# A change to a kernel

A Trainium2 kernel in raw Bass. Each change is traced through the code before it is run; then its result is given, and at the end why.

## The inputs

From the reference program:

~~~python
D_MODEL = 1024
BATCH = 1
SEQ = 256
DEPTH = 1
N_HEADS_A = 8
HEAD_DIM = 64
N_KV_GROUPS = 2
Q_PER_GROUP = N_HEADS_A // N_KV_GROUPS
D_ATTN = N_HEADS_A * HEAD_DIM
D_KV = N_KV_GROUPS * HEAD_DIM
CMP_BLOCK = 32
CMP_STRIDE = 16
CMP_HIDDEN = 256
SLC_BLOCK = 64
N_SELECT = 16
N_LOCAL = 2
WINDOW = 512
Q_CHUNK = 128
ATTN_SCALE = HEAD_DIM ** -0.5
NEG = -1e30
FORCE_SCORE = 1e4
D_RNN = D_MODEL
N_RNN_BLOCKS = 16
RNN_BLOCK = D_RNN // N_RNN_BLOCKS
CONV_WIDTH = 4
LRU_C = 8.0
D_FF = 4 * D_MODEL
EPS = 1e-6
IN_SIZES = (D_ATTN, D_KV, D_KV, D_KV, D_KV, D_KV, D_KV, N_HEADS_A * 3, D_RNN, D_RNN, D_MODEL, D_MODEL)
IN_SPLITS = tuple(int(v) for v in np.cumsum(IN_SIZES)[:-1])
D_IN = int(sum(IN_SIZES))
DEPTH_2 = 2
Q_BLOCK = 128
RMS_EPS = 1e-6
NEG_INF = -1e30
A_HEADS = 8
A_LATENT = 256
IDX_HEADS = 8
IDX_DIM = 64
TOPK_MAX = 256
B_HEADS = 4
C_HEADS = 16
REL_BUCKETS = 32
REL_MAX_DIST = 128
REL_HEADS = A_HEADS + B_HEADS
PEER_HEADS = 8
PEER_QDIM = 256
PEER_NKEYS = 128
def setup_inputs(seed=0):
    out = dict(first_inputs(seed))
    for name, value in second_inputs(seed + 1).items():
        if name != "x":
            out[name + "_2"] = value
    return out
def setup_inputs(seed=0):
    import zlib
    import numpy as np
    out = dict(_drawn_inputs(seed))
    spreads = {}
    factors = {'norm1_w': 4.917,
     'cmp_pos_k': 8.0,
     'cmp_pos_v': 2.999,
     'conv_b': 3.28,
     'lru_b_a': 8.0,
     'lru_b_i': 8.0,
     'norm2_w': 2.669,
     'norm_mix_2': 5.18,
     'norm_ffn_2': 4.563,
     'norm_final_2': 2.794,
     'a_kv_norm_2': 8.0,
     'b_lambda_2': 2.811,
     'b_subln_2': 8.0}
    for name, (base, spread) in spreads.items():
        noise = np.random.default_rng([zlib.crc32(name.encode()), seed]).standard_normal(out[name].shape)
        drawn = base * np.exp(spread * noise) if base else spread * noise
        out[name] = __import__('jax').numpy.asarray(drawn.astype(out[name].dtype))
    for name, factor in factors.items():
        out[name] = (out[name] * factor).astype(out[name].dtype)
    return out
~~~

## The kernel

This version passes the check below. Parts that the changes do not touch are left out, as marked.

~~~python
import math
from contextlib import ExitStack
import concourse.bass as bass
from concourse import mybir
F32 = mybir.dt.float32
U32 = mybir.dt.uint32
ACT = mybir.ActivationFunctionType
ALU = mybir.AluOpType
AX = mybir.AxisListType
P = 128
S = 256
NT = S // P
D = 1024
KC = D // P
WRING = 4
ARING = 4
GRING = 16
ROUND = 8
NEG = -1e30
EPS = 1e-6
NCMP = 15
NKEYS = 128
# ... lines 23 to 28 stand in the diff
          ("uprnn", 8, 8), ("out", 8, 8), ("mlp1", 32, 32), ("mlp2", 32, 8), ("ein", 12, 12),
          ("ein2", 12, 12), ("ukv", 2, 6), ("eout0", 8, 8), ("pq00a", 8, 8), ("pq00b", 8, 8), ("eout1", 8, 8), ("pq01a", 8, 8), ("pq01b", 8, 8),
          ("oin0", 25, 25), ("oout0", 8, 8), ("pq10a", 8, 8), ("pq10b", 8, 8), ("oin1", 25, 25), ("oout1", 8, 8),
          ("pq11a", 8, 8), ("pq11b", 8, 8)]
UNIT0, OUT0 = {}, {}
_u, _o = 0, 0
for _n, _a, _b in STREAM:
# ... lines 36 to 38 left out
N_OUT = {n: b for n, _, b in STREAM}
ZQ, ZKC, ZVC, ZKS, ZVS, ZKW, ZVW, ZG, ZXR, ZGR, ZGA, ZGB = 0, 4, 6, 8, 9, 10, 11, 12, 13, 21, 29, 37
EQA, ECKV, EQI, EKI, EWI, EQB, EKB, EVB = 0, 4, 6, 10, 11, 12, 16, 20
OQ, OK, OV, OF = 0, 8, 16, 24
VEC = {}
_c = 0
for _n, _w in [("norm1", 8), ("norm2", 8), ("final1", 8), ("conv_w", 32), ("conv_b", 8), ("b_a", 8),
               ("b_i", 8), ("lam", 8), ("c", 8), ("ada_b", 96), ("mix", 16), ("ffn", 16), ("final2", 8),
               ("kvn", 2), ("subln", 1), ("bf", 1), ("pos_k", 16), ("pos_v", 16), ("blam", 4),
               ("rel", 12)]:
# ... lines 49 to 51 left out
CON = {}
_c = 0
for _n, _w in [("ident", 128), ("mean", 128), ("mean128", 128), ("ones", 128), ("causal", 256),
               ("cmask", 32), ("cbias", 32), ("iota", 16), ("ind", 16), ("flip", 128), ("buckets", 384)]:
# ... lines 56 to 97 stand in the diff
        def sb(name, shape, dt=F32):
            return ctx.enter_context(nc.sbuf_tensor(name, shape, dt))
# ... lines 100 to 104 left out
        X = sb("X", [P, KC * S])
        N = sb("N", [P, KC * S])
        Z = sb("Z", [P, 45 * S])
        W = sb("W", [P, GRING * D])
        AT = sb("AT", [P, KC * S])
        vec = sb("vec", [P, NVEC])
        con = sb("con", [P, NCON])
        wsm = sb("wsm", [P, 896])
# ... lines 113 to 121 left out
        PT = sb("PT", [P, 2, 512])
# ... lines 123 to 131 left out
        tiny = sb("tiny", [P, 64])
# ... lines 133 to 135 left out
        gate = crow[:, 3 * S:3 * S + NT * SLOTS]
        psL = ps("psL", [P, 4, 512])
        psS = ps("psS", [P, 2, 512])
# ... lines 139 to 144 left out
        def C(name, w, parts=P, a=0):
            return con[0:parts, CON[name] + a:CON[name] + a + w]
# ... lines 147 to 150 left out
        def toks(t, u, T, parts=slice(0, P), w=P):
            return t[parts, u * S + T * P:u * S + T * P + w]
# ... lines 153 to 159 left out
        def query(l, T, hp):
            if l == 0:
                return Z[:, 4 * S + hp * P:4 * S + (hp + 1) * P]
            return toks(Z, (OQ if hp < 8 else OV) + hp % 8, T)
        def scratch(l, T):
            if l == 0 and T == 0:
                return Z[:, 33 * S:41 * S], [Z[:, u * S:(u + 1) * S] for u in (41, 42, 43, 20, 21, 22, 23)]
# ... lines 167 to 172 stand in the diff
        diag = [C("flip", P, a=i * P) for i in range(4)]
        pacc = psL[:, 2:4, :]
# ... lines 175 to 179 left out
        unit_done, out_taken = sem("unit_done"), sem("out_taken")
# ... lines 181 to 206 left out
        key_scores, key_taken, best_in, gexp = (
            sem(n) for n in ("key_scores", "key_taken", "best_in", "gexp"))
        idx_ready = sem("idx_ready")
        row_landed = [sem(f"row_landed{j}") for j in range(GRING)]
        row_dve, row_pe, act_ready, w_ready = (sem(n) for n in ("row_dve", "row_pe", "act_ready", "w_ready"))
# ... lines 212 to 238 left out
        def spread(n, j, of):
            return n * (j + 1) // of - n * j // of
# ... lines 241 to 249 left out
        for T in range(NT):
# ... lines 251 to 259 left out
        for T in range(NT):
# ... lines 261 to 273 left out
        for T in range(NT):
            for j in range(8):
                jobs.append(dict(kind="forget", T=T, rows=[slice(0, 64), slice(64, 128)],
                                 q=[OQ + j] * 2, k=[OK + j] * 2, bias=[causal(T)] * 2, fac=[None, None],
                                 v=[lambda kt, j=j: VT[:, kt * 1024 + j * P:kt * 1024 + (j + 1) * P]] * 2,
                                 slot=[0, 1], cmp=None, head=[2 * j, 2 * j + 1],
                                 outs=[(0, slice(0, 64), j), (1, slice(64, 128), j)]))
        for n, jb in enumerate(jobs):
# ... lines 282 to 289 stand in the diff
        @block.sync
        def _(sp):
            sp.dma_start(vec[:], vecs).then_inc(vec_in, 16)
            sp.dma_start(con[:], cons).then_inc(con_in, 16)
# ... lines 294 to 315 left out
            sp.dma_start(out, N[:]).then_inc(stored, 16)
            sp.wait_ge(stored, 16)
        @block.gpsimd
        def _(pool):
# ... lines 320 to 327 left out
                ada_load(j, 0)
            with pool.Fori(1, 96 // ARING) as i:
# ... lines 330 to 339 stand in the diff
                slot, at = SLOT[n], t % NT * SLOTS + i
                pool.indirect_dma_start(
                    W[:, slot * D:(slot + 1) * D], None, experts_u if kind == "u" else experts_v,
                    bass.IndirectOffsetOnAxis(ap=idx[:, at:at + 1], axis=0)
                ).then_inc(row_landed[slot], 16)
        @block.tensor
        def _(pe):
            def mm(o, l, r, first=True, last=True):
                return pe.matmul(o, l, r, start=first, stop=last)
            stream = {"tile": None}
            turns = [0]
            def begin(t):
                stream.update(tile=t, done=0, place=0)
            def rows(n):
                t = stream["tile"]
                if t is None:
                    return
                stream["done"] = min(stream["done"] + n, NROUND)
                upto = PER if stream["done"] == NROUND else max(stream["done"] * ROUND - BEHIND, 0)
                for p in range(stream["place"], upto):
                    who, count = FREED[t * PER + p]
# ... lines 361 to 367 stand in the diff
                    pe.wait_ge(row_landed[slot], LANDED[t * PER + p])
                    for b in range(2):
                        m = mm(pacc[:, b, :], diag[(count - 1) % 4],
                               W[:, slot * D + b * 512:slot * D + (b + 1) * 512], first, last)
                    m.then_inc(row_pe, 1)
                stream["place"] = max(stream["place"], upto)
            def project(name, rhs, cols=S):
                if OUT0[name]:
                    pe.wait_ge(out_taken, OUT0[name])
                def unit(j, i):
                    w = weights_at(pe, name, j, i)
                    if not (isinstance(i, int) and OUT0[name] + i * 8 + j < 4):
                        pe.wait_ge(out_taken, OUT0[name] + i * 8 + j - 3)
                    for k in range(KC):
# ... lines 382 to 390 stand in the diff
                    if j == 1 and turns[0]:
                        pe.wait_ge(turn_taken, turns[0])
                    for k in range(KC):
                        m = mm(beside[j % 2][:, 0:P], w[:, k * P:(k + 1) * P], rhs(k), k == 0, k == KC - 1)
                    m.then_inc(unit_done, 1)
                    rows(after(j))
            def in2_unit(u):
                name, at = in2_at(u)
                w = weights_at(pe, name, at)
                if u < 2:
                    pe.wait_ge(out_taken, OUT0["in2a"])
                else:
                    last, at = in2_at(u - 2)
                    pe.wait_ge(out_taken, OUT0[last] + at + 1)
# ... lines 405 to 413 left out
            def attention(kind):
                js = JOBS[kind]
                if kind in ("even1", "odd0", "odd1"):
                    pe.wait_ge(key_taken, {"even1": 4, "odd0": 8, "odd1": 12}[kind])
                def scores(jb):
# ... lines 419 to 424 left out
                    for m in range(2):
                        r = jb["rows"][m]
                        o = score(kind, n, m, w)
                        last = mm(o, toks(Z, jb["q"][m], T, r), toks(Z, jb["k"][m], 0, r, w),
                                  True, jb["kind"] != "forget")
                        if jb["kind"] == "forget":
                            h = jb["head"][m]
                            last = mm(o, N[r, h * P:(h + 1) * P], toks(Z, OF, 0, r, w), False, True)
                    last.then_inc(scores_ready, 1)
                def turn_maps(jb):
# ... lines 435 to 438 left out
                    at = 0
                    for m in range(2):
                        for kt in range(T + 1):
                            last = pe.transpose(psT[:, at * P:(at + 1) * P],
# ... lines 443 to 445 left out
                def values(jb):
# ... lines 447 to 450 left out
                    for slot in sorted(set(jb["slot"])):
                        parts = [(m, kt) for m in range(2) if jb["slot"][m] == slot for kt in range(T + 1)]
                        o = psO[:, slot * P:(slot + 1) * P]
                        for a, (m, kt) in enumerate(parts):
                            at = m * (T + 1) + kt
                            last = mm(o, jb["v"][m](kt), PT[:, n % 2, at * P:(at + 1) * P], a == 0,
                                      a == len(parts) - 1 and jb["cmp"] is None)
                        if jb["cmp"] is not None:
                            c = jb["cmp"]
                            last = mm(o, VTc[0:NCMP, 0:P], W[0:NCMP, 6144 + c * P:6144 + (c + 1) * P],
# ... lines 461 to 473 left out
            def turn(pairs, tile=psT):
                if turns[0]:
                    pe.wait_ge(turn_taken, turns[0])
                for o, src in pairs:
                    last = pe.transpose(o, src, ident)
# ... lines 479 to 594 left out
            def ein2_unit(u):
                w = weights_at(pe, "ein2", u)
                pe.wait_ge(out_taken, OUT0["ein2"] + u - 3)
# ... lines 598 to 607 left out
            for T in range(NT):
                for h in range(8):
# ... lines 610 to 613 left out
                    mm(psS[:, n % 2, 0:keys_of(T)], toks(Z, EQI + h // 2, T, r),
                       toks(Z, EKI, 0, r, keys_of(T))).then_inc(li_ready, 1)
                    if n + 2 < N_OUT["ein2"]:
                        ein2_unit(n + 2)
            pe.wait_ge(out_taken, OUT0["ein2"] + 12)
# ... lines 619 to 628 left out
            for kt in range(NT):
                pe.wait_ge(out_taken, OUT0["ukv"] + kt + 1)
# ... lines 631 to 634 left out
            pe.wait_ge(out_taken, OUT0["ukv"] + 6)
# ... lines 636 to 638 left out
            def even(T):
# ... lines 640 to 642 left out
                mm(psO[:, 0:512], C("mean128", P), N[:, 0:512]).then_inc(od_ss, 1)
                pe.wait_ge(od_ready, T + 1)
                project_beside(f"eout{T}", lambda k: toks(AT, k, T), lambda j: j % 4 == 0, lambda j: 0)
                peer(0, T, NORM[f"even{T}"])
            def peer(l, T, norm):
# ... lines 648 to 672 stand in the diff
                    turn([(psT[:, a * P:(a + 1) * P], acc[T][:, (q * 4 + a) * P:(q * 4 + a + 1) * P])
                          for a in range(4)])
            def odd(T):
# ... lines 676 to 681 left out
                pe.wait_ge(out_taken, OUT0[f"oin{T}"] + 25)
# ... lines 683 to 701 left out
        def _(dve):
            steps = [0]
            def link(ins):
                steps[0] += 1
                ins.then_inc(dve_step, 1)
                dve.wait_ge(dve_step, steps[0])
            def stt(o, a, s, b, op0, op1):
                return dve.scalar_tensor_tensor(out=o, in0=a, scalar=s, in1=b, op0=op0, op1=op1)
            def ts(o, a, s1, s2, op0, op1=None):
                return dve.tensor_scalar(o, a, s1, s2, op0) if op1 is None else dve.tensor_scalar(o, a, s1, s2, op0, op1)
            def tt(o, a, b, op):
                return dve.tensor_tensor(o, a, b, op)
# ... lines 714 to 720 left out
            def beside_nsa(a):
# ... lines 722 to 724 left out
                if 0 <= k < KC:
                    dve.wait_ge(out_taken, OUT0["in2b"] + 4)
# ... lines 727 to 734 left out
            stream = {"tile": None}
            def begin(t):
                stream.update(tile=t, done=0)
            def rows(n):
                t = stream["tile"]
                if t is None:
                    return
# ... lines 742 to 753 stand in the diff
                                g_ = gate[:, at:at + CHUNK]
                                tt(g_, g_, dots[:, at:at + CHUNK], ALU.mult).then_inc(w_ready, 1)
                        if kind == "v" and i % CHUNK == 0:
                            dve.wait_ge(w_ready, t * (SLOTS // CHUNK) + i // CHUNK + 1)
                        if who != "dve":
                            continue
                        dve.wait_ge(row_landed[slot], LANDED[t * PER + p])
                        if kind == "u":
                            if i == 0:
                                dve.wait_ge(h_held, t + 1)
                            dve.scalar_tensor_tensor(out=row, in0=row, scalar=1.0, in1=hps, op0=ALU.mult, op1=ALU.mult,
                                                     accum_out=dots[:, col:col + 1]).then_inc(row_dve, 1)
                        elif stream.get("acc") != t:
                            ts(acc[T], row, gate[:, col:col + 1], None, ALU.mult).then_inc(row_dve, 1)
                            stream.update(acc=t, last=count)
                        else:
                            dve.wait_ge(row_dve, stream["last"])
                            stt(acc[T], row, gate[:, col:col + 1], acc[T], ALU.mult, ALU.add).then_inc(row_dve, 1)
                            stream["last"] = count
                    stream["done"] = r + 1
            def rows_end():
                t = stream["tile"]
                if t is None:
# ... lines 777 to 783 stand in the diff
                for o in range(8):
                    if o % 4 == 0:
                        rows(1)
                    dve.wait_ge(unit_done, UNIT0[name] + o + 1)
                    p = psL[:, o % 4, 0:S] if T is None else beside[o % 2][:, 0:P]
                    x = chunk(X, o) if T is None else toks(X, o, T)
                    if gcol is None:
                        tt(x, p, x, ALU.add).then_inc(out_taken, 1)
                    else:
                        stt(x, p, mod[:, gcol + o:gcol + o + 1], x, ALU.mult, ALU.add).then_inc(out_taken, 1)
                dve.wait_ge(out_taken, OUT0[name] + 8)
            def norm(n, wcol, shift=None, dst=None, T=None):
                dst = N if dst is None else dst
                w = S if T is None else P
                def part(t, k):
# ... lines 799 to 801 left out
                dve.reciprocal(var[:, 0:w], var[:, 0:w]).then_inc(rv_ready, 1)
# ... lines 803 to 812 left out
            def attention(kind):
                js = JOBS[kind]
                def front(jb):
# ... lines 816 to 831 left out
                    ts(mx[:, b, 2:4], mx[:, b, 0:2], -1.0, None, ALU.mult).then_inc(smax_ready, 1)
# ... lines 833 to 950 left out
            ts(tiny[:, 48:56], tiny[:, 32:40], -8.0, None, ALU.mult).then_inc(lru_dve, 1)
            dve.wait_ge(lru_act, 2)
            link(tt(Wt[1][:], Wt[3][:], Wt[3][:], ALU.mult))
            stt(Wt[2][:], Wt[1][:], 1.0, Wt[2][:], ALU.add, ALU.mult).then_inc(lru_dve, 1)
# ... lines 955 to 961 left out
            tt(Wt[1][:], Wt[1][:], zu(ZGR, 8), ALU.mult).then_inc(lru_dve, 1)
            dve.wait_ge(sig_ready, 1)
            for o in range(8):
# ... lines 965 to 968 left out
                tt(chunk(N, o), psL[:, o % 4, 0:S], zu(ZGA + o), ALU.mult).then_inc(out_taken, 1)
            for o in range(8):
                dve.wait_ge(unit_done, UNIT0["uprnn"] + o + 1)
                link(tt(zu(ZGB + o), psL[:, o % 4, 0:S], zu(ZGB + o), ALU.mult))
                tt(chunk(N, o), chunk(N, o), zu(ZGB + o), ALU.add).then_inc(out_taken, 1)
            residual("out")
            norm(1, lambda k: V("norm2", k))
            def square_and_ada(j, i):
                dve.wait_ge(vec_in, 16)
                dve.wait_ge(out_taken, OUT0["mlp1"] + i * 8 + j + 1)
                z = Z[:, bass.ds(i * 8 * S + j * S, S)]
                tt(z, z, z, ALU.mult).then_inc(hsq_ready, 1)
# ... lines 981 to 983 left out
            for o in range(8):
                dve.wait_ge(unit_done, UNIT0["mlp2"] + 4 * o + 4)
                tt(chunk(X, o), psL[:, o % 2, 0:S], chunk(X, o), ALU.add).then_inc(out_taken, 1)
            dve.wait_ge(out_taken, OUT0["mlp2"] + 8)
# ... lines 988 to 991 left out
            for l in range(2):
                for a, wname in enumerate(("mix", "ffn")):
                    o = (2 * l + a) * KC
                    m = stt(amul[:, o:o + KC], mod[:, l * 48 + a * 24 + 8:l * 48 + a * 24 + 16], 1.0,
                            V(wname, l * 8, l * 8 + 8), ALU.add, ALU.mult)
            link(m)
# ... lines 998 to 1003 stand in the diff
            ts(wi[:], psT[:, 0:2 * P].rearrange("p (t c) -> p t c", t=2)[:, :, 0:8], 8.0 ** -0.5, None, ALU.mult
               ).then_inc(turn_taken, 1)
            dve.wait_ge(lam_exp, 1)
            link(tt(tiny[:, 59:60], tiny[:, 57:58], tiny[:, 56:57], ALU.subtract))
            link(ts(tiny[:, 60:61], tiny[:, 59:60], -LAM_INIT, None, ALU.add))
            dve.wait_ge(ckv_ss, 1)
            link(ts(var[:, 0:S], psO[:, 0:S], 4.0, EPS, ALU.mult, ALU.add))
            dve.reciprocal(var[:, 0:S], var[:, 0:S]).then_inc(rv_ready, 1)
# ... lines 1012 to 1015 left out
            def select(T):
                s = sel[T][:, 0:keys_of(T)]
                for r in range(8):
                    link(dve.max(out=m8[:, T, :], in_=s))
                    link(dve.match_replace(out=s, in_to_replace=m8[:, T, :], in_values=s, imm_value=-3e38))
                link(ts(s, s, -2e38, NEG, ALU.is_gt, ALU.mult))
# ... lines 1022 to 1045 left out
            for kt in range(NT):
                if kt == 0:
                    dve.wait_ge(h_ready, 18)
                else:
                    dve.wait_ge(unit_done, UNIT0["ukv"] + 2)
# ... lines 1051 to 1058 stand in the diff
                dve.reciprocal(rstd[:, 0:512], var[:, 0:512]).then_inc(od_rv, 1)
                dve.wait_ge(od_rstd, T + 1)
                o = tile_of(AT, 4, 4, T)
                link(stt(o, o, V("subln"), rstd[:, 0:512].rearrange("p (c s) -> p c s", c=4), ALU.mult, ALU.mult))
                ts(o, o, 1.0 - LAM_INIT, None, ALU.mult).then_inc(od_ready, 1)
                residual(f"eout{T}", 16, T)
                peer(0, T, NORM[f"even{T}"])
            def peer(l, T, n):
                rows(1)
                norm(n, lambda k: amul[:, (2 * l + 1) * KC + k:(2 * l + 1) * KC + k + 1], shift=l * 48 + 24, T=T)
# ... lines 1069 to 1103 stand in the diff
                    rows(rounds_ * point[0] // 16 - rounds_ * (point[0] - 1) // 16)
                def best16(src, v, ix, cnt):
                    for a in range(cnt):
                        m = dve.max(out=v[:, a, 0:8], in_=src[:, a, :])
                    link(m)
                    between()
                    for a in range(cnt):
                        dve.max_index(out=ix[:, a, 0:8], in_max=v[:, a, 0:8], in_values=src[:, a, :])
                    between()
                    for a in range(cnt):
                        m = dve.match_replace(out=src[:, a, :], in_to_replace=v[:, a, 0:8],
                                              in_values=src[:, a, :], imm_value=-3e38)
                    link(m)
                    between()
                    for a in range(cnt):
                        m = dve.max(out=v[:, a, 8:16], in_=src[:, a, :])
                    link(m)
                    between()
                    for a in range(cnt):
# ... lines 1123 to 1154 stand in the diff
                for q in range(2):
                    dve.wait_ge(turned, turns[0] + 1)
# ... lines 1157 to 1164 left out
            def odd(T):
# ... lines 1166 to 1170 left out
                dve.wait_ge(out_taken, OUT0[f"oin{T}"] + 25)
# ... lines 1172 to 1207 left out
        def _(act):
            steps = [0]
            def link(ins):
                steps[0] += 1
                ins.then_inc(act_step, 1)
                act.wait_ge(act_step, steps[0])
            def f(o, i, fn, **k):
                return act.activation(o, i, fn, **k)
            def outputs_of(name):
                return [(out_taken, OUT0[name] + k + 1) for k in range(KC)]
            stream = {"tile": None}
            def begin(t):
                stream.update(tile=t, done=0)
            def rows(n):
                t = stream["tile"]
                if t is None:
# ... lines 1224 to 1230 stand in the diff
                            act.wait_ge(row_dve, count)
                            d_ = dots[:, col - CHUNK + 1:col + 1]
# ... lines 1233 to 1239 stand in the diff
                            act.wait_ge(w_ready, t * (SLOTS // CHUNK) + i // CHUNK + 1)
                            if count > 4:
                                act.wait_ge(row_pe, count - 4)
                            f(diag[(count - 1) % 4], ident, ACT.Copy, scale=gate[:, col:col + 1]).then_inc(diag_ready, 1)
                    stream["done"] = r + 1
            def norm(n, waits, T=None, sq=N, within=0, after=0):
                w = S if T is None else P
                for k, (done, count) in enumerate(waits):
                    if k % 4 == 0:
                        rows(within)
                    act.wait_ge(done, count)
# ... lines 1251 to 1255 left out
            def take_in2(us):
                for u in us:
                    name, at = in2_at(u)
                    act.wait_ge(unit_done, UNIT0[name] + at + 1)
                    f(zu(ZXR + u), psL[:, 2 + u % 2, 0:S], ACT.Copy).then_inc(out_taken, 1)
            def attention(kind):
# ... lines 1262 to 1272 left out
                def turned_maps(jb):
# ... lines 1274 to 1278 left out
                    f(PT[:, n % 2, 0:w], psT[:, 0:w], ACT.Copy).then_inc(pt_copied, 1)
# ... lines 1280 to 1287 left out
            act.dma_start(X[:], x_dram).then_inc(x_in, 16)
# ... lines 1289 to 1314 left out
            act.wait_ge(out_taken, OUT0["lru"] + 16)
# ... lines 1316 to 1318 left out
            f(tiny[:, 40:48], tiny[:, 40:48], ACT.Ln, bias=1.0).then_inc(lru_act, 1)
# ... lines 1320 to 1337 left out
            f(tiny[:, 56:58], psO[:, 256:258], ACT.Exp).then_inc(lam_exp, 1)
            act.wait_ge(out_taken, OUT0["ein"] + 12)
            f(AT[:, 0:512], zu(ECKV, 2), ACT.Square).then_inc(ckv_sq, 1)
            def take_ein2(u):
                act.wait_ge(unit_done, UNIT0["ein2"] + u + 1)
                f(zu(EQB + u), psL[:, u % 4, 0:S], ACT.Copy).then_inc(out_taken, 1)
# ... lines 1344 to 1347 left out
            for n in range(16):
# ... lines 1349 to 1352 left out
                f(work[:, n % 2, 0:w], psS[:, n % 2, 0:w], ACT.Relu, scale=0.125).then_inc(li_relu, 1)
# ... lines 1354 to 1356 left out
            def turn_take(o, src):
                act.wait_ge(turned, turns[0] + 1)
                turns[0] += 1
                f(o, src, ACT.Copy).then_inc(turn_taken, 1)
            def peer(l, T, n, name):
# ... lines 1362 to 1397 stand in the diff
                act.wait_ge(o_copied, 24 + 8 * T)
                f(N[:, 0:512].rearrange("p (c s) -> p c s", c=4), tile_of(AT, 4, 4, T), ACT.Square).then_inc(od_sq, 1)
# ... lines 1400 to 1402 left out
            def odd(T):
                turns[0] += 2
                norm(NORM[f"odd{T} mix"], [(turn_taken, TURNS_PEER[0, T])] * KC, T, after=1)
                for j in range(25):
                    act.wait_ge(unit_done, UNIT0[f"oin{T}"] + j + 1)
                    f(toks(Z, j, T), beside[j % 2][:, 0:P], ACT.Copy).then_inc(out_taken, 1)
# ... lines 1409 to 1427 left out
def kernel(**a):
# ... lines 1429 to 1433 left out
    def units(w):
# ... lines 1435 to 1438 left out
        for start, count, place in parts:
# ... lines 1440 to 1446 left out
    first = units(np.concatenate(pieces, 1))
    stream = {"in": first[:13], "in2a": first[13:17], "in2b": first[17:]}
# ... lines 1449 to 1477 left out
        for T in range(NT):
# ... lines 1479 to 1487 left out
    def rows(v):
        return np.concatenate([v, np.zeros((P - v.shape[0], v.shape[1]), f)])
# ... lines 1490 to 1510 left out
    cons = {
# ... lines 1512 to 1515 left out
        "iota": np.tile(np.arange(16, dtype=f), (P, 1)), "buckets": buckets,
# ... lines 1517 to 1532 left out
~~~

## The check

Each version is built for the chip and then run in the instruction-level simulator with its race detector on. The run must end, and the outputs must be finite and agree with the reference within bounds. A version can fail by a data race, a semaphore race, a deadlock, NaN or inf, wrong values, a read of memory that it has not written, or a refusal by the build. The simulator fills memory that was never written with NaN and refuses most reads of bytes that still belong to an earlier tile. The race detector takes semaphore waits and drains, with what follows from them, as order. Queue order serves between TensorE's matmuls and transposes, except in the row-tile case below; on another engine it does not order a compute instruction's write after an earlier compute instruction's read, whatever the distance. It also counts as data races, when nothing orders them, two engines on one PSUM bank and 32-partition quadrant, reads included; two matmuls from different row tiles of one tiling mode into one bank and quadrant; and two Pool instructions in which different Q7 cores both read or both write the same 16 partitions, the cores being counted from each operand's start partition. A wait on an engine's compute instruction covers its earlier compute instructions. Most reads of SBUF or PSUM bytes last written under another tensor's name are refused, padding included.

## Change 1, to the kernel above

~~~diff
--- before.py
+++ after.py
@@ -23,6 +23,7 @@
 NEXP = NKEYS * NKEYS
 TOPK = 16
 PH = 8
+NCAND = 80
 SLOTS = PH * TOPK
 LAM_INIT = 0.8 - 0.6 * math.exp(-0.3 * 0)
 STREAM = [("in", 13, 13), ("in2a", 4, 4), ("cmp", 8, 4), ("in2b", 28, 28), ("lru", 2, 16), ("upattn", 4, 8),
@@ -56,42 +57,49 @@
     CON[_n] = _c
     _c += _w
 NCON = _c
-LEAD = 32
+LEADS = [24, 32, 32, 32]
 CHUNK = 16
 PER = 2 * SLOTS
 NROUND = PER // ROUND
-PLACE = []
-for _p in range(PER):
-    _q = _p - LEAD
-    if _q < 0:
-        PLACE.append(("u", _p))
-    elif _p >= PER - LEAD:
-        PLACE.append(("v", _p - SLOTS))
-    else:
-        PLACE.append(("v", _q // 2) if _q % 2 else ("u", LEAD + _q // 2))
-def on_pe(i):
-    return i % 2 == 0
-DVE_SLOTS = [11, 11, 11, 9]
-FREED, SLOT, BEFORE, LANDED = [], [], [], []
+def places(lead):
+    made = []
+    for p in range(PER):
+        q = p - lead
+        if q < 0:
+            made.append(("u", p))
+        elif p >= PER - lead:
+            made.append(("v", p - SLOTS))
+        else:
+            made.append(("v", q // 2) if q % 2 else ("u", lead + q // 2))
+    return made
+PLACES = [places(lead) for lead in LEADS]
+V_AT = [{i: p for p, (kind, i) in enumerate(made) if kind == "v"} for made in PLACES]
+EARLY_V, EARLY_PLACES = 24, 64
+def on_pe(t, i):
+    return i % 2 == 0 or t == 0 and i < EARLY_V
+FREED, SLOT, BEFORE, LANDED, PE_ROWS = [], [], [], [], []
 _rows = {"dve": 0, "pe": 0}
 _taken, _uses = [None] * GRING, [0] * GRING
 for _n in range(4 * PER):
-    _kind, _i = PLACE[_n % PER]
-    _who = "pe" if _kind == "v" and on_pe(_i) else "dve"
+    _t, _p = _n // PER, _n % PER
+    _kind, _i = PLACES[_t][_p]
+    _who = "pe" if _kind == "v" and on_pe(_t, _i) else "dve"
     _rows[_who] += 1
     FREED.append((_who, _rows[_who]))
-    _dve_slots = DVE_SLOTS[_n // PER]
-    _slot = min(range(_dve_slots) if _who == "dve" else range(_dve_slots, GRING),
+    _share = 8 if _n < EARLY_PLACES else 11
+    _slot = min(range(_share) if _who == "dve" else range(_share, GRING),
                 key=lambda s: (-1 if _taken[s] is None else _taken[s], s))
     SLOT.append(_slot)
     BEFORE.append(None if _taken[_slot] is None else FREED[_taken[_slot]])
     _taken[_slot] = _n
     _uses[_slot] += 1
     LANDED.append(16 * _uses[_slot])
-V_PE = _rows["pe"] // 4
+    if _p == PER - 1:
+        PE_ROWS.append(_rows["pe"])
 AHEAD = 6
 BEHIND = 6
-V_AT = {_i: _p for _p, (_kind, _i) in enumerate(PLACE) if _kind == "v"}
+PARTS = [((0, 2), (2, 2), (4, 4))] + [((0, 4), (4, 4))] * 3
+PARTS_DONE = [0, 3, 5, 7]
 def build(nc, x_dram, c_row, ada, weights, small, vecs, cons, experts_u, experts_v, out):
     ctx = ExitStack()
     with ctx:
@@ -167,6 +175,7 @@
             return bias[:, 0:8 * S], [bias[:, u * S:(u + 1) * S] for u in range(8, 15)]
         def tile_of(t, u, n, T):
             return t[:, u * S:(u + n) * S].rearrange("p (c s) -> p c s", s=S)[:, :, T * P:(T + 1) * P]
+        first_place = tiny[:, 16:32]
         cprob, kcT, VTc = W[:, 1280:1536], W[:, 1536:1552], W[:, 1664:1792]
         Wt = [W[:, i * KC * S:(i + 1) * KC * S] for i in (1, 0, 2, 3)]
         ident = C("ident", P)
@@ -282,8 +291,8 @@
             jb["n"] = n
         JOBS = {"nsa": jobs[0:16], "even0": jobs[16:24], "even1": jobs[24:32],
                 "odd0": jobs[32:40], "odd1": jobs[40:48]}
-        BESIDE = {(0, 0): (0, 0, 3), (0, 1): (2, 6, 8), (1, 0): (2, 5, 6), (1, 1): (2, 5, 6)}
-        FIRST = {(0, 0): 3, (0, 1): 0, (1, 0): 0, (1, 1): 0}
+        BESIDE = {(0, 0): (0, 0, 0), (0, 1): (2, 6, 6), (1, 0): (2, 5, 6), (1, 1): (2, 5, 6)}
+        FIRST = (2, 4)
         NORM = {"even0": 4, "even1": 5, "odd0 mix": 6, "odd0": 7, "odd1 mix": 8, "odd1": 9, "final": 10}
         TURNS_PEER = {(0, 0): 11, (0, 1): 17, (1, 0): 23, (1, 1): 25}
         block = ctx.enter_context(nc.Block())
@@ -330,10 +339,11 @@
                 for j in range(ARING):
                     ada_load(j, i)
             for n in range(4 * PER):
-                kind, i = PLACE[n % PER]
+                kind, i = PLACES[n // PER][n % PER]
                 t = n // PER
-                if kind == "u" and i % (SLOTS // 2) == 0:
-                    pool.wait_ge(idx_ready, 2 * t + 1 + i // (SLOTS // 2))
+                for part, (head, _) in enumerate(PARTS[t]):
+                    if kind == "u" and i == head * TOPK:
+                        pool.wait_ge(idx_ready, PARTS_DONE[t] + part + 1)
                 if BEFORE[n] is not None:
                     who, count = BEFORE[n]
                     pool.wait_ge(row_pe if who == "pe" else row_dve, count)
@@ -361,7 +371,7 @@
                     if who != "pe":
                         continue
                     slot = SLOT[t * PER + p]
-                    first, last = count % V_PE == 1, count % V_PE == 0
+                    first, last = count == (PE_ROWS[t - 1] if t else 0) + 1, count == PE_ROWS[t]
                     if first and t:
                         pe.wait_ge(acc_taken, t)
                     pe.wait_ge(diag_ready, count)
@@ -382,9 +392,9 @@
                         m = mm(psL[:, j % 4, 0:cols], w[:, k * P:(k + 1) * P], rhs(k), k == 0, k == KC - 1)
                     m.then_inc(unit_done, 1)
                 rounds(pe, N_OUT[name], unit, peel=OUT0[name] == 0)
-            def project_beside(name, rhs, before, after):
+            def project_beside(name, rhs, before, after, units=None):
                 pe.wait_ge(out_taken, OUT0[name])
-                for j in range(N_OUT[name]):
+                for j in units or range(N_OUT[name]):
                     rows(before(j))
                     w = weights_at(pe, name, j)
                     pe.wait_ge(out_taken, OUT0[name] + j - 1)
@@ -648,25 +658,35 @@
                 norm_sum(norm, T)
                 rows(1)
                 pe.wait_ge(n_ready, norm + 1)
+                def scores_of_keys(name, q):
+                    n = (l * NT + T) * 4 + q
+                    if n >= 2:
+                        pe.wait_ge(key_taken, n - 1)
+                    for a in range(4):
+                        hp = q * 4 + a
+                        m = mm(psS[:, n % 2, a * P:(a + 1) * P], query(l, T, hp),
+                               wsm[:, 384 + (l * 2 + hp % 2) * P:384 + (l * 2 + hp % 2 + 1) * P])
+                    m.then_inc(key_scores, 1)
                 for half, name in enumerate((f"pq{l}{T}a", f"pq{l}{T}b")):
-                    project_beside(name, lambda k: toks(N, k, T), lambda j: 0,
-                                   lambda j: spread(BESIDE[l, T][half], j, 8))
-                    pe.wait_ge(out_taken, OUT0[name] + 8)
-                    for q in range(2 * half, 2 * half + 2):
-                        n = (l * NT + T) * 4 + q
-                        if n >= 2:
-                            pe.wait_ge(key_taken, n - 1)
-                        for a in range(4):
-                            hp = q * 4 + a
-                            m = mm(psS[:, n % 2, a * P:(a + 1) * P], query(l, T, hp),
-                                   wsm[:, 384 + (l * 2 + hp % 2) * P:384 + (l * 2 + hp % 2 + 1) * P])
-                        m.then_inc(key_scores, 1)
+                    if (l, T) == (0, 0):
+                        for quarter in range(2):
+                            project_beside(name, lambda k: toks(N, k, T), lambda j: 0, lambda j: 0,
+                                           range(4 * quarter, 4 * quarter + 4))
+                            pe.wait_ge(out_taken, OUT0[name] + 4 * quarter + 4)
+                            scores_of_keys(name, 2 * half + quarter)
+                    else:
+                        project_beside(name, lambda k: toks(N, k, T), lambda j: 0,
+                                       lambda j: spread(BESIDE[l, T][half], j, 8))
+                        pe.wait_ge(out_taken, OUT0[name] + 8)
+                        for q in range(2 * half, 2 * half + 2):
+                            scores_of_keys(name, q)
                     if half == 0:
                         for q in range(2):
                             turn([(psT[:, a * P:(a + 1) * P], toks(N, q * 4 + a, T)) for a in range(4)])
                 rows(NROUND)
                 begin(l * NT + T)
-                rows(FIRST[l, T])
+                if (l, T) == (0, 0):
+                    rows(sum(FIRST))
             def peer_out(l, T):
                 pe.wait_ge(acc_taken, l * NT + T + 1)
                 for q in range(2):
@@ -742,12 +762,12 @@
                 T = t % NT
                 for r in range(stream["done"], min(stream["done"] + n, NROUND)):
                     for p in range(r * ROUND, (r + 1) * ROUND):
-                        kind, i = PLACE[p]
+                        kind, i = PLACES[t][p]
                         who, count = FREED[t * PER + p]
                         slot, col = SLOT[t * PER + p], T * SLOTS + i
                         row = W[:, slot * D:(slot + 1) * D]
                         for g in range(SLOTS // CHUNK):
-                            if V_AT[g * CHUNK] - AHEAD == p:
+                            if V_AT[t][g * CHUNK] - AHEAD == p:
                                 c = t * (SLOTS // CHUNK) + g + 1
                                 at = T * SLOTS + g * CHUNK
                                 dve.wait_ge(act_ready, c)
@@ -777,7 +797,7 @@
                     return
                 rows(NROUND)
                 dve.wait_ge(row_dve, stream["last"])
-                dve.wait_ge(row_pe, (t + 1) * V_PE)
+                dve.wait_ge(row_pe, PE_ROWS[t])
                 a_ = acc[t % NT].rearrange("p (b n) -> p b n", b=2)
                 tt(a_, pacc, a_, ALU.add).then_inc(acc_taken, 1)
             def residual(name, gcol=None, T=None):
@@ -998,6 +1018,9 @@
             norm(3, lambda k: amul[:, k:k + 1], shift=0)
             tt(tiny[0:64, 0:2], vec[0:64, VEC["blam"]:VEC["blam"] + 4:2], vec[0:64, VEC["blam"] + 1:VEC["blam"] + 4:2],
                ALU.mult).then_inc(lam_in, 1)
+            ts(first_place[:, 0:8], C("iota", 8), 8.0, 8.0, ALU.mult, ALU.add)
+            link(ts(first_place[:, 8:16], C("iota", 8, a=8), 64.0, None, ALU.add))
+            dve.memset(first_place[:, 0:1], 0.0)
             project_copy("ein", 12, Z)
             dve.wait_ge(turned, turns[0] + 1)
             turns[0] += 1
@@ -1051,8 +1074,6 @@
                 dve.tensor_copy(VT[:, kt * 512:(kt + 1) * 512], psL[:, kt, :]).then_inc(out_taken, 1)
             dve.wait_ge(bias_ready, 9)
             def even(T):
-                if T:
-                    select(1)
                 attention(f"even{T}")
                 dve.wait_ge(od_ss, T + 1)
                 link(ts(var[:, 0:512], psO[:, 0:512], EPS, None, ALU.add))
@@ -1069,35 +1090,57 @@
                 before, first, second = BESIDE[l, T]
                 rows(before)
                 turns[0] += 2
-                search(l, T, 0, first)
-                if (l, T) == (0, 0):
+                g = l * NT + T
+                if g == 0:
+                    select(1)
+                    search(l, T, 0, 0)
+                    gate_in(0, 0)
                     begin(0)
-                search(l, T, 1, second)
-                best = scratch(l, T)[1][3][:, 0:P].rearrange("p (q n) -> p q n", q=8)
-                gt = gate[:, T * SLOTS:(T + 1) * SLOTS].rearrange("p (h k) -> p h k", h=8)
-                tt(gt, best, best[:, :, 0:1].to_broadcast([P, 8, 16]), ALU.subtract).then_inc(best_in, 1)
-                dve.wait_ge(gexp, l * NT + T + 1)
-                link(dve.tensor_reduce(tiny[:, 0:8], gt, AX.X, ALU.add))
-                link(dve.reciprocal(tiny[:, 0:8], tiny[:, 0:8]))
-                link(tt(gt, gt, tiny[:, 0:8][:, :, None].to_broadcast([P, 8, 16]), ALU.mult))
-                if (l, T) != (0, 0):
+                    search(l, T, 1, FIRST[0])
+                    gate_out(0, 0)
+                    gate_in(0, 1)
+                    search(l, T, 2, FIRST[1])
+                    gate_out(0, 1)
+                    gate_in(0, 2)
+                    gate_out(0, 2)
+                else:
+                    search(l, T, 0, first)
+                    search(l, T, 1, second)
+                    gate_in(g, None)
+                    gate_out(g, None)
                     rows_end()
-                    begin(l * NT + T)
-            def search(l, T, half, rounds_):
+                    begin(g)
+            def gate_of(g, part):
+                h, n = PARTS[g][part] if part is not None else (0, PH)
+                at = g % NT * SLOTS + h * TOPK
+                gt = gate[:, at:at + n * TOPK].rearrange("p (h k) -> p h k", h=n)
+                return h, n, gt, part + 1 if part is not None else len(PARTS[0]) + g
+            def gate_in(g, part):
+                h, n, gt, count = gate_of(g, part)
+                best = scratch(g // NT, g % NT)[1][3][:, h * TOPK:(h + n) * TOPK].rearrange("p (q n) -> p q n", q=n)
+                tt(gt, best, best[:, :, 0:1].to_broadcast([P, n, 16]), ALU.subtract).then_inc(best_in, 1)
+            def gate_out(g, part):
+                h, n, gt, count = gate_of(g, part)
+                dve.wait_ge(gexp, count)
+                link(dve.tensor_reduce(tiny[:, h:h + n], gt, AX.X, ALU.add))
+                link(dve.reciprocal(tiny[:, h:h + n], tiny[:, h:h + n]))
+                link(tt(gt, gt, tiny[:, h:h + n][:, :, None].to_broadcast([P, n, 16]), ALU.mult))
+            def search(l, T, part, rounds_):
                 sc8, small7 = scratch(l, T)
-                H = P // 2
-                sc = sc8[:, half * 8 * P:(half + 1) * 8 * P]
+                head, nh = PARTS[l * NT + T][part]
+                H = nh * TOPK
+                sc = sc8[:, head * 2 * P:(head + nh) * 2 * P]
                 def mine(t, parts=1):
-                    return t[:, half * parts * H:(half + 1) * parts * H]
-                lists = sc.rearrange("p (q n) -> p q n", q=8)
-                val = mine(small7[0], 2).rearrange("p (q n) -> p q n", q=8)
-                vix = mine(small7[1], 2).bitcast(U32).rearrange("p (q n) -> p q n", q=8)
-                ixf = mine(small7[2], 2).rearrange("p (q n) -> p q n", q=8)
-                best = mine(small7[3][:, 0:P]).rearrange("p (q n) -> p q n", q=4)
+                    return t[:, head * TOPK * parts:(head + nh) * TOPK * parts]
+                lists = sc.rearrange("p (q n) -> p q n", q=2 * nh)
+                val = mine(small7[0], 2).rearrange("p (q n) -> p q n", q=2 * nh)
+                vix = mine(small7[1], 2).bitcast(U32).rearrange("p (q n) -> p q n", q=2 * nh)
+                ixf = mine(small7[2], 2).rearrange("p (q n) -> p q n", q=2 * nh)
+                best = mine(small7[3][:, 0:P]).rearrange("p (q n) -> p q n", q=nh)
                 bix = mine(small7[3][:, P:S]).bitcast(U32)
                 ab, abf, sides = mine(small7[4], 2).bitcast(U32), mine(small7[5], 2), mine(small7[6], 2)
-                cand = sc.rearrange("p (h i j) -> p h i j", h=4, i=16)
-                candh = sc.rearrange("p (h n) -> p h n", h=4)
+                picks = sc.rearrange("p (h i j) -> p h i j", h=nh, i=16)
+                cand = sc[:, 0:nh * NCAND].rearrange("p (h n) -> p h n", h=nh)
                 point = [0]
                 def between():
                     point[0] += 1
@@ -1123,32 +1166,46 @@
                         m = dve.max_index(out=ix[:, a, 8:16], in_max=v[:, a, 8:16], in_values=src[:, a, :])
                     link(m)
                     between()
-                dve.wait_ge(key_taken, (l * NT + T) * 4 + 2 * half + 2)
-                best16(lists, val, vix, 8)
+                dve.wait_ge(key_taken, (l * NT + T) * 4 + (head + nh) // 2)
+                best16(lists, val, vix, 2 * nh)
                 link(dve.tensor_copy(ixf, vix))
                 v4 = val.rearrange("p (h s) n -> p h s n", s=2)
-                link(tt(cand, v4[:, :, 0, :][:, :, :, None].to_broadcast([P, 4, 16, 16]),
-                        v4[:, :, 1, :][:, :, None, :].to_broadcast([P, 4, 16, 16]), ALU.add))
+                v0, v1 = v4[:, :, 0, :], v4[:, :, 1, :]
+                tt(cand[:, :, 0:16], v0[:, :, 0:1].to_broadcast([P, nh, 16]), v1, ALU.add)
+                tt(cand[:, :, 16:72].rearrange("p h (i j) -> p h i j", j=8),
+                   v0[:, :, 1:8][:, :, :, None].to_broadcast([P, nh, 7, 8]),
+                   v1[:, :, 0:8][:, :, None, :].to_broadcast([P, nh, 7, 8]), ALU.add)
+                link(tt(cand[:, :, 72:80], v0[:, :, 8:16], v1[:, :, 0:1].to_broadcast([P, nh, 8]), ALU.add))
                 between()
-                best16(candh, best, bix.rearrange("p (q n) -> p q n", q=4), 4)
-                dve.tensor_scalar(ab[:, 0:H], bix, 4, None, ALU.logical_shift_right)
-                link(dve.tensor_scalar(ab[:, H:2 * H], bix, 15, None, ALU.bitwise_and))
-                link(dve.tensor_copy(abf, ab))
+                best16(cand, best, bix.rearrange("p (q n) -> p q n", q=nh), nh)
                 f4 = ixf.rearrange("p (h s) n -> p h s n", s=2)
+                place, low = abf[:, 0:H], abf[:, H:2 * H]
+                step = mine(small7[4], 2)[:, 0:H].rearrange("p (h i) -> p h i", h=nh)
+                dve.tensor_copy(step[:, :, 0:1], f4[:, :, 0, 0:1])
+                tt(step[:, :, 1:16], f4[:, :, 0, 1:16], f4[:, :, 0, 0:15], ALU.subtract)
+                dve.tensor_copy(place, bix)
+                link(dve.tensor_scalar(ab[:, H:2 * H], bix, 7, None, ALU.bitwise_and))
+                link(dve.tensor_copy(low, ab[:, H:2 * H]))
+                link(tt(sides[:, 0:H], place, low, ALU.subtract))
+                stt(sides[:, 0:H], place, 16.0, sides[:, 0:H], ALU.is_lt, ALU.mult)
+                link(stt(low, place, 72.0, low, ALU.is_lt, ALU.mult))
+                link(tt(low, low, sides[:, 0:H], ALU.add))
                 for side in range(2):
-                    pick = abf[:, side * H:(side + 1) * H].rearrange("p (h k) -> p h k", h=4)
-                    it = con[:, CON["iota"]:CON["iota"] + 16]
-                    link(tt(cand, pick[:, :, :, None].to_broadcast([P, 4, 16, 16]),
-                            it[:, None, None, :].to_broadcast([P, 4, 16, 16]), ALU.is_equal))
+                    pick = (low if side else place).rearrange("p (h k) -> p h k", h=nh)
+                    marks = con[:, CON["iota"]:CON["iota"] + 16] if side else first_place
+                    numbers = f4[:, :, 1, :] if side else step
+                    link(tt(picks, pick[:, :, :, None].to_broadcast([P, nh, 16, 16]),
+                            marks[:, None, None, :].to_broadcast([P, nh, 16, 16]),
+                            ALU.is_equal if side else ALU.is_ge))
                     between()
-                    link(tt(cand, cand, f4[:, :, side, :][:, :, None, :].to_broadcast([P, 4, 16, 16]), ALU.mult))
+                    link(tt(picks, picks, numbers[:, :, None, :].to_broadcast([P, nh, 16, 16]), ALU.mult))
                     between()
-                    link(dve.tensor_reduce(sides[:, side * H:(side + 1) * H].rearrange("p (h k) -> p h k", h=4),
-                                           cand, AX.X, ALU.add))
+                    link(dve.tensor_reduce(sides[:, side * H:(side + 1) * H].rearrange("p (h k) -> p h k", h=nh),
+                                           picks, AX.X, ALU.add))
                     if side == 0:
                         between()
                 link(stt(abf[:, 0:H], sides[:, 0:H], float(NKEYS), sides[:, H:2 * H], ALU.mult, ALU.add))
-                at = T * SLOTS + half * H
+                at = T * SLOTS + head * TOPK
                 ts(idx[:, at:at + H], abf[:, 0:H], float(l * NEXP), None, ALU.add).then_inc(idx_ready, 1)
             def peer_out(l, T):
                 gcol = l * 48 + 40
@@ -1224,7 +1281,7 @@
                     return
                 for r in range(stream["done"], min(stream["done"] + n, NROUND)):
                     for p in range(r * ROUND, (r + 1) * ROUND):
-                        kind, i = PLACE[p]
+                        kind, i = PLACES[t][p]
                         who, count = FREED[t * PER + p]
                         col = t % NT * SLOTS + i
                         if kind == "u" and i % CHUNK == CHUNK - 1:
@@ -1233,7 +1290,7 @@
                             f(d_, d_, ACT.Gelu_apprx_tanh).then_inc(act_ready, 1)
                         if p + AHEAD >= PER:
                             continue
-                        kind, i = PLACE[p + AHEAD]
+                        kind, i = PLACES[t][p + AHEAD]
                         who, count = FREED[t * PER + p + AHEAD]
                         col = t % NT * SLOTS + i
                         if who == "pe":
@@ -1362,36 +1419,47 @@
                 norm(n, outputs_of(name), T, within=1, after=1)
                 sc8, _ = scratch(l, T)
                 g = l * NT + T
+                def keys(q):
+                    act.wait_ge(key_scores, g * 4 + q + 1)
+                    f(sc8[:, q * 512:(q + 1) * 512], psS[:, q % 2, :], ACT.Copy).then_inc(key_taken, 1)
                 for half, name in enumerate((f"pq{l}{T}a", f"pq{l}{T}b")):
                     for j in range(8):
                         act.wait_ge(unit_done, UNIT0[name] + j + 1)
                         f(query(l, T, half * 8 + j), beside[j % 2][:, 0:P], ACT.Copy).then_inc(out_taken, 1)
                         rows(spread(BESIDE[l, T][half], j, 8))
+                        if g == 0 and j % 4 == 3:
+                            keys(2 * half + j // 4)
                     if half == 0 and g:
-                        act.wait_ge(idx_ready, 2 * g)
-                    for q in range(2 * half, 2 * half + 2):
-                        act.wait_ge(key_scores, g * 4 + q + 1)
-                        f(sc8[:, q * 512:(q + 1) * 512], psS[:, q % 2, :], ACT.Copy).then_inc(key_taken, 1)
+                        act.wait_ge(idx_ready, PARTS_DONE[g])
+                    if g:
+                        for q in range(2 * half, 2 * half + 2):
+                            keys(q)
                     if half == 0:
                         for q in range(2):
                             turn_take(h_t[T][:, q * 512:(q + 1) * 512], psT[:])
                         if not g:
                             hold(T)
-                rows(BESIDE[l, T][2])
-                best_exp(l, T)
-                rows(NROUND)
-                begin(l * NT + T)
-                if g:
+                            best_exp(0, 0)
+                if g == 0:
+                    best_exp(0, 1)
+                    begin(0)
+                    rows(sum(FIRST))
+                    best_exp(0, 2)
+                else:
+                    rows(BESIDE[l, T][2])
+                    best_exp(g, None)
+                    rows(NROUND)
+                    begin(g)
                     hold(T)
-                rows(FIRST[l, T])
             def hold(T):
                 act.wait_ge(turn_taken, turns[0])
                 for b in range(2):
                     m = f(hps[:, b * 512:(b + 1) * 512], h_t[T][:, b * 512:(b + 1) * 512], ACT.Copy)
                 m.then_inc(h_held, 1)
-            def best_exp(l, T):
-                act.wait_ge(best_in, l * NT + T + 1)
-                g_ = gate[:, T * SLOTS:(T + 1) * SLOTS]
+            def best_exp(g, part):
+                h, n = PARTS[g][part] if part is not None else (0, PH)
+                act.wait_ge(best_in, part + 1 if part is not None else len(PARTS[0]) + g)
+                g_ = gate[:, g % NT * SLOTS + h * TOPK:g % NT * SLOTS + (h + n) * TOPK]
                 f(g_, g_, ACT.Exp).then_inc(gexp, 1)
             def even(T):
                 attention(f"even{T}")
~~~

### Trace

1. The diff, hunk by hunk.
- NCAND = 80 is the size of the candidate list per head.
- LEADS, PLACES, V_AT and on_pe become per tile; SLOT shares become 8 or 11 of GRING = 16; PE_ROWS, PARTS and PARTS_DONE are new.
- `first_place = tiny[:, 16:32]` is new.
- BESIDE and FIRST change; pool waits on `idx_ready` per part.
- PE: first/last use PE_ROWS; `project_beside` gains `units`; key scores come per quarter for tile 0 (psS banks, `key_scores`, `key_taken`).
- DVE: PLACES and V_AT lookups, `row_pe` wait, first_place writes, `select(1)` moved, peer split in parts (`best_in`, `gexp`), a rewritten search.
- ACT: PLACES lookups, `keys(q)`, split best_exp, changed `rows` calls.

2. PLACES for lead 24. p = 0..23 are u0..23. p = 24 to 231 have q = 0..207: even q gives u(24+q/2), up to u127 at q = 206; odd q gives v(q//2), v0 at p = 25 and v103 at q = 207. p = 232..255 gives v104..127. All 256 are present once. V_AT[g*16] - 6 for g = 0 is 25 - 6 = 19. The chunk holding u0..15 ends at p = 15, below 19, so `act_ready` 1 can be met. For g = 1, v16 is at p = 57, trigger 51; u31 is at q = 14, p = 38. For g = 7, v112 is at p = 240, trigger 234; u127 is at p = 230. Closed in order.

3. ACT prefetches diagonals AHEAD = 6 places. At p = 19 ACT needs `w_ready` for chunk 0, which DVE issues at its own p = 19 after `act_ready` 1. ACT gave that at p = 15, after `row_dve` of u15. For p = 15, ACT's wait on a DVE count needs DVE to have reached p = 15, and DVE does so without ACT's `rows`. For the diagonal of count c, ACT waits `row_pe` ≥ c - 4. In tile 0, v0..23 are all on PE at places 25, 27, 29 and so on, so a prefetch of 6 places spans three rows; PE needs the diagonal of c - 4, issued earlier. PE has BEHIND = 6 only in how far it issues. Does that stall? PE waits in its own queue and reaches place p only after done*8 - 6. If ACT has called rows(n) to done = 6, it covers p up to 47 plus 6, so v at 53 is the PE row numbered 15 (v14). It needs `row_pe` 11, v10 at place 45. PE with done = 6 covers places below 42. So ACT waits until PE issues more; PE's next calls follow from its FIRST sum and later beside work.

4. That is the riskiest count, so FIRST is traced. PE: `rows(sum(FIRST))` = 6 rounds, upto = 48 - 6 = 42, rows v0..v8 (places 25..41), nine rows. ACT: after best_exp(0, 1), begin(0) and rows(6), p = 0..47, prefetching places 6..53. Diagonals go to v14 (place 53): count 15 needs `row_pe` ≥ 11. PE has issued only nine in this call. ACT then goes on to best_exp(0, 2), and only afterwards to even1 work. PE after rows(6) returns from peer(0,0), with even(1) attention still to come. To issue row 10 (place 43), PE must call rows again, and what comes before that decides.

5. Lines of even(T) on PE are left out (640 to 642), as is the attention body, where rows calls between jobs may stand. In PE attention "even1" waits `key_taken` 4, which ACT gives in keys(3), before its rows(6). Scores of job 0 need Q and K in Z, done earlier, so PE can pass its `scores`. Before turning maps it waits for DVE's maps, and DVE must leave peer(0,0) first. DVE: after gate_in(0,2) comes `gate_out(0, 2)`, waiting `gexp` 3, which ACT gives in best_exp(0, 2) after its rows(6). If ACT is stuck at count 11, then DVE is stuck, and PE proceeds only if a rows call comes before it needs DVE's maps.

6. How did the earlier code stand? FIRST[0,0] was 3 with lead 32 and every second v on PE: rows(3) covers places to 23 plus 6, below the first v at 33. So no diagonal beyond four was needed. With the other tiles FIRST was 0. Now check the count on the new sequence exactly. ACT's `if count > 4: act.wait_ge(row_pe, count - 4)`. At p = 47, p + AHEAD = 53, q = 29, odd, v14; on_pe(0, 14) is true. At PE, count is the running number: v0 is 1, so v14 is 15, wait `row_pe` ≥ 11. Row 11 is v10, place 24 + 21 = 45. PE's upto is `max(stream["done"] * ROUND - BEHIND, 0)` = 42, so places 0..41, last v8 at 41 and count 9. At p = 43, prefetch 49 is v12, count 13, wait 9: met. At p = 45, prefetch 51 is v13, count 14, wait 10: place 43, not issued in that call. So ACT stops at p = 45 until PE's next rows.

7. Does PE's next rows come free? ACT is stopped before best_exp(0, 2), with DVE's part 2 unfinished. DVE's attention "even1" has not begun, so `smax_ready` and later signals for it are absent. PE passes what needs neither. Printed PE attention: `scores(jb)` with `scores_ready`, then `turn_maps`, then `values`; the lines that call them, 461 to 473, are left out. The common software pipeline issues scores of job 0 and 1, then rows, then turn_maps. A rows call after the first scores would set done = 7 and upto = 50, releasing v9..v12 (places 43..49): counts 10..13. They need diagonals 10..13, which ACT has issued by p = 43. Then ACT gets wait 10 (p = 45) and 11 (p = 47) and goes on. PE's own row waits for `row_landed`: rows at places to 49 with pool in order.

8. Would pool and DVE supply them? Pool places 0..49 include u up to u36 (place 48). Part 1 covers heads 2..3, i = 32..63, whose idx comes from search 1 with DVE in rows(FIRST[0]) = 2 rounds, and FIRST[1] = 4 in search 2. `idx_ready` 2 precedes search 2. u36 at place 48 is beyond round 6, and needs only a slot. DVE's u rows to place 47 are all done in searches 1 and 2. DVE at p = 19 needs `act_ready` 1, so ACT's rows: begun after best_exp(0, 1), which needs gate_in(0, 1), issued after search 1. rows(2) covers p 0..15 only, so p = 19 falls in search 2, when ACT is free. At p = 51 chunk 1 is outside. For i = 16 the DVE wait on `w_ready` 2 is not reached. The `kind == "v" and i % CHUNK == 0` wait at p = 25 needs `w_ready` 1, DVE's own. Closed for DVE.

9. Slots: for n < 64 DVE rows use slots 0..7, PE rows 8..15. u8 takes slot 0 and waits `row_dve` 1. PE row 9 (v8) takes slot 8 and waits `row_pe` 1. At n = 64 the DVE share becomes 11, slots 8..10 last taken by PE; BEFORE carries ("pe", count), so pool waits it, and DVE reads after `row_landed`. A pool stall is in order: place 41, v8, waits `row_pe` 1, place 25. PE row 1 needs diagonal 1, ACT p = 19. Fine. A wait on one engine's count alone covers the last taker.

10. PE_ROWS: tile 0 gives 24 plus 52 even ones of 24..127, so 76; then 140, 204, 268. first = PE_ROWS[t-1] + 1; matches `row_pe` wait in rows_end. diag reuse is by count and is consistent with PE's `(count - 1) % 4`.

11. Semaphores: `idx_ready` totals 3, 5, 7, 9 against PARTS_DONE 0, 3, 5, 7. ACT's half-0 wait at g = 1 is 3. `gexp` counts: parts 1..3, then len(PARTS[0]) + g = 4, 5, 6. Matches `best_in`. key waits: part 0 needs 1, part 1 needs 2, part 2 needs 4; for g = 1, 4+2 and 4+4. psS: n ≥ 2 waits `key_taken` n - 1; consistent.

12. Does ACT's best_exp(0, 0) come before keys(2), while PE runs on? best_exp(0, 0) waits `best_in` 1 from search 0, needing `key_taken` 1. DVE's `select(1)` precedes it and needs only earlier scores. The `turns` takes come before. `PE` for g = 0 quarter 2 waits `out_taken`, ACT; released. No cycle.

13. Search arithmetic. Candidates: row 0 × 16, rows 1..7 × 8, rows 8..15 × column 0. Any top-16 pair satisfies (i+1)(j+1) ≤ 16: row 1 has j ≤ 7, row 8 has j = 0. Complete. bix: place < 16 gives i = 0, j = place; 16..71 give i = place//8 - 1; ≥ 72 gives i = place - 64. first_place is 0, 16, 24, .., 64, 72, .., 79; index 8 is 64 + 8 = 72. Step sums telescope to f4[i]. low: place & 7, zeroed at ≥ 72, plus place - low if place < 16. Right.

14. Hazards: `ab` high half aliases small7[4], whose low half is step, both disjoint. `stt(sides..)` reads the linked sides. picks overwrites sc, where cand is read by best16, linked. `place` copy, then the link on a later DVE instruction covers it. The memset of first_place[:, 0:1] comes after the linked op, which covers the earlier ts write, and later links cover the memset. tiny 16:32 is overlapped by no printed access; `tiny[:, 32:40]` and 40:48 are apart, but left-out lines may touch it.

15. select(1) moved earlier reads sel[1] and m8; scratch(0, 0) uses Z units 33..43 and 20..23. Where sel lives is left out. bix for parts and `best` alias separate halves by head. PE reads N for turn in the half-0 block, unchanged.

16. Weighing: the one open suspicion is step 6, ACT held at p = 45 until PE's next rows call. Its deciding lines are left out; ordinary placement after the first scores would release it. If the first rows call came only after DVE's even1 maps, DVE at `gexp` 3, ACT at `row_pe` 10 and PE would form a cycle. Everything else closes. The forecast is a pass, with deadlock the rival; the riskiest new access is the diagonal write held by `act.wait_ge(row_pe, count - 4)`.

Verdict before the run: it passes the check (chance of passing: 60 in 100).

### Result

The version deadlocked.

~~~text
DeadlockException: Deadlock detected!
simulate(): machine quiescent with 10 timeline(s) still parked — deadlock:
  Core 0: DVE waits for ACT, ACT waits for PE, PE waits for DVE.
  The program has branches, so an instruction said to be still to come may never run.
  Core 0: DVE is stuck at I-10978 (Reciprocal, kernel.py:857): exp_done (Sem132) is 24 and must be >= 25. ACT I-14776 (Activation, kernel.py:1272) would add 1, but comes 5 instructions after I-14769, where ACT is stuck; 23 more instructions would add to it.
  Core 0: ACT is stuck at I-14769 (Activation, kernel.py:1272): row_pe (Sem196) is 13 and must be >= 14. PE I-6383 (Matmult, kernel.py:358) would add 1, but comes 14 instructions after I-6366, where PE is stuck; 254 more instructions would add to it.
  Core 0: PE is stuck at I-6366 (EventSemaphore, just before kernel.py:452): p_ready (Sem133) is 24 and must be >= 25. DVE I-10981 (TensorScalarPtr, kernel.py:731) would add 1, but comes 2 instructions after I-10978, where DVE is stuck; 23 more instructions would add to it.
  Core 0: SP is stuck at I-16148 (FusedRegOps, just before kernel.py:308): unit_done (Sem108) is 189 and must be >= 190. PE I-6589 (Matmult, k
~~~

## Trying a fix

Step 6 saw the shortage one round early. In the message, `row_pe` is 13: PE has issued `v0` to `v12`, the last at place 49, so `done` is 7 and `upto` is 56 - 6 = 50. ACT's seventh round prefetches to place 61. Place 59 is `v17`, count 18, needing `row_pe` 14, which is place 51. ACT therefore never reaches `exp_done` 25, DVE gives no `p_ready` 25, and PE waits for that. `EARLY_V` in `on_pe` set this off by putting a PE row on every second place. After R rounds ACT reaches place 8R+5; four dense rows earlier is 8R-3, beyond `BEHIND = 6`. With `AHEAD = 6` kept, PE must reach 8R-3 in round R where its next `rows` call waits for work that ACT does after its own round. The four diagonals fill `flip` and `buckets`, so `BEHIND` is the place; rounds 8 and 9 are short likewise.

~~~diff
--- before.py
+++ after.py
@@ -98,5 +98,5 @@
         PE_ROWS.append(_rows["pe"])
 AHEAD = 6
-BEHIND = 6
+BEHIND = 2
 PARTS = [((0, 2), (2, 2), (4, 4))] + [((0, 4), (4, 4))] * 3
 PARTS_DONE = [0, 3, 5, 7]
~~~

After R rounds PE's `upto` becomes 8R-2, which includes place 8R-3, so ACT's seventh round finds 15 rows for count 19. PE's last diagonal is made at place 8R-9, still in ACT's previous round, so no later round is needed. First rows of each tile stay in their rounds. Rows are awaited sooner, but the slots they need are freed earlier. The left-out order of calls, or a race in `first_place` hidden so far, remains the risk. Chance of passing: 71 in 100.

The patched version passed the check.

The run confirms that a lag of 2 removes the cycle and that no other failure was hidden behind it; the patched version was not run on a chip. The patch cures the fault, keeping `EARLY_V` and `FIRST`. It gives up four places of PE's slack in all four tiles, though the dense early rows are in tile 0 only; a lag chosen per round inside PE's `rows` would be another place to mend.

## Why change 1 failed

The rule comes from the code: where PE's next `rows` call waits for work that ACT does after its own round, the PE rows between PE's `upto` and ACT's last prefetched place must not exceed the four diagonals. The first stall, after six rounds, also exceeded them, but PE's next call did not wait for ACT there. Before the change, outside each tile's last `LEAD` places, PE took one row in four places, so the gap held three.

A chip would hang too, since the Trainium skill's hang guide names unsatisfiable semaphore waits as a cause.

The trace in hindsight. Step 7 stopped one round short, and step 16's "Everything else closes" rested on it and was false. The arithmetic of steps 4 and 6 was right: after `rows(sum(FIRST))` ACT needs 11 where PE has issued nine. Step 7 let one more PE round release that, "ACT gets wait 10 (p = 45) and 11 (p = 47) and goes on", and stopped there. It had itself listed PE's rows at that round as ending at count 13, but never ran ACT's own seventh round.

Step 3 had met the same stall at `done` 6 and left it at "So ACT waits until PE issues more". It did not turn it into a rule for every round: six rows in the AHEAD + BEHIND gap against the ring of four. `AHEAD = 6`, `BEHIND = 6`, `count - 4` and `on_pe` were all printed.

Step 16's "ordinary placement after the first scores would release it" looked at the first stall only. Its rival, deadlock, was what happened, one round later than it looked.

To carry over. When a change makes one engine's rows denser in a stream where a producer runs AHEAD places and a consumer lags BEHIND, count the rows inside AHEAD + BEHIND places against the ring depth, and repeat the count at the next round, not only the first. A count above the depth closes a cycle where the consumer's next round waits for work that the producer does after its own; elsewhere it only stalls the producer.
